# A change to a kernel

A Trainium2 kernel in raw Bass. Each change is traced through the code before it is run; then its result is given, and at the end why.

## The inputs

From the reference program:

~~~python
D_MODEL = 1024
BATCH = 1
SEQ = 128
DEPTH = 2
DEC_BATCH = 1
DEC_SEQ = 512
PAST_LEN = 128
GRID_W = 64
D_CONV = 512
CONV_WIDTH = 31
N_HEADS = 4
HEAD_DIM = 64
V_DIM = 2 * HEAD_DIM
D_QK = N_HEADS * 2 * HEAD_DIM
D_ATTN = N_HEADS * V_DIM
D_MIX = D_CONV + D_ATTN
D_IN = 2 * D_CONV + 2 * D_QK + D_ATTN
N_EXPERTS = 16
EC_FACTOR = 2
D_EXPERT = 1024
ROPE_BASE = 10000.0
ROPE_AXIS = HEAD_DIM // 2
EPS = 1e-6
Q_BLOCK = 128
kernel_name = "hymba_conformer_diffattn_ec_dit_step"
_drawn_inputs = setup_inputs
def setup_inputs(seed: int = 0) -> dict:
    key = jax.random.key(seed)
    ks = jax.random.split(key, 32)
    def nrm(k, shape, scale):
        return jax.random.normal(k, shape, jnp.float32) * scale
    gain = lambda k, shape: 1.0 + nrm(k, shape, 0.01)
    return {
        "x_prompt": nrm(ks[0], (BATCH, SEQ, D_MODEL), 1.0),
        "x_sample": nrm(ks[1], (DEC_BATCH, DEC_SEQ, D_MODEL), 1.0),
        "c": nrm(ks[2], (DEC_BATCH, D_MODEL), 1.0),
        "cache_k": nrm(ks[3], (DEC_BATCH, DEPTH, PAST_LEN, N_HEADS, 2, HEAD_DIM), 1.0),
        "cache_v": nrm(ks[4], (DEC_BATCH, DEPTH, PAST_LEN, N_HEADS, V_DIM), 1.0),
        "c_ctx": nrm(ks[5], (D_MODEL,), 1.0),
        "norm1_g": gain(ks[6], (DEPTH, D_MODEL)),
        "w_mod": nrm(ks[7], (DEPTH, D_MODEL, 6 * D_MODEL), 0.5 * D_MODEL ** -0.5),
        "b_mod": nrm(ks[8], (DEPTH, 6 * D_MODEL), 0.02),
        "w_in": nrm(ks[9], (DEPTH, D_MODEL, D_IN), D_MODEL ** -0.5),
        "conv_w": nrm(ks[10], (DEPTH, CONV_WIDTH, D_CONV), CONV_WIDTH ** -0.5),
        "conv_b": nrm(ks[11], (DEPTH, D_CONV), 0.02),
        "conv_ln_g": gain(ks[12], (DEPTH, D_CONV)),
        "conv_ln_b": nrm(ks[13], (DEPTH, D_CONV), 0.02),
        "lambda_q1": nrm(ks[14], (DEPTH, HEAD_DIM), 0.1),
        "lambda_k1": nrm(ks[15], (DEPTH, HEAD_DIM), 0.1),
        "lambda_q2": nrm(ks[16], (DEPTH, HEAD_DIM), 0.1),
        "lambda_k2": nrm(ks[17], (DEPTH, HEAD_DIM), 0.1),
        "subln_g": gain(ks[18], (DEPTH, V_DIM)),
        "w_out": nrm(ks[19], (DEPTH, D_MIX, D_MODEL), D_MIX ** -0.5),
        "norm2_g": gain(ks[20], (DEPTH, D_MODEL)),
        "w_router": nrm(ks[21], (DEPTH, D_MODEL, N_EXPERTS), D_MODEL ** -0.5),
        "w_gate": nrm(ks[22], (DEPTH, N_EXPERTS, D_MODEL, D_EXPERT), D_MODEL ** -0.5),
        "w_up": nrm(ks[23], (DEPTH, N_EXPERTS, D_MODEL, D_EXPERT), D_MODEL ** -0.5),
        "w_down": nrm(ks[24], (DEPTH, N_EXPERTS, D_EXPERT, D_MODEL), D_EXPERT ** -0.5),
        "final_norm_g": gain(ks[25], (D_MODEL,)),
    }
def setup_inputs(seed=0):
    import zlib
    import numpy as np
    out = dict(_drawn_inputs(seed))
    spreads = {}
    factors = {'norm1_g': 5.74,
     'conv_b': 6.766,
     'conv_ln_g': 8.0,
     'conv_ln_b': 8.0,
     'lambda_k2': 2.717,
     'subln_g': 8.0,
     'norm2_g': 6.4,
     'final_norm_g': 5.554}
    for name, (base, spread) in spreads.items():
        noise = np.random.default_rng([zlib.crc32(name.encode()), seed]).standard_normal(out[name].shape)
        drawn = base * np.exp(spread * noise) if base else spread * noise
        out[name] = __import__('jax').numpy.asarray(drawn.astype(out[name].dtype))
    for name, factor in factors.items():
        out[name] = (out[name] * factor).astype(out[name].dtype)
    return out
~~~

## The kernel

This version passes the check below. Parts that the changes do not touch are left out, as marked.

~~~python
import math
from contextlib import ExitStack
import numpy as np
import concourse.bass as bass
from concourse import mybir
D = 1024
DEPTH = 2
N_CTX, N_LAT, PAST = 128, 512, 128
N_TOK = N_CTX + N_LAT
H, HD = 4, 64
VD = 2 * HD
D_CONV, TAPS = 512, 31
# ... lines 13 to 15 left out
CAP_CTX, CAP_LAT = 2 * N_CTX // EXPERTS, 2 * N_LAT // EXPERTS
CAP = CAP_LAT + CAP_CTX
EPS = 1e-6
P = 128
KD = D // P
TILES = N_TOK // P
CH = D_CONV // P
HALO = TAPS // 2
U_LEN = HALO + N_CTX + HALO + N_LAT + HALO
C_LEN = N_CTX + HALO + N_LAT
LAT0 = N_CTX + HALO
# ... lines 27 to 33 stand in the diff
HALF = P // 2
STRIP = P // 4
PROJ_ORDER = (0, 1, 3, 2, 4)
BLOCKS = 4 * BLK + TILES
# ... lines 38 to 45 left out
ATT = TILES * H
# ... lines 47 to 49 left out
    def __init__(self, sem, per_layer, unit=1):
        self.sem, self.per_layer, self.unit = sem, per_layer, unit
    def at(self, layer, n):
        return self.sem, (n + layer * self.per_layer) * self.unit
def build(nc, x_prompt, x_sample, c, cache_k, cache_v, c_ctx, norm1_g, w_mod, b_mod, w_in, conv_w, conv_b,
# ... lines 55 to 59 left out
    AX = mybir.AxisListType.X
    lam_init = [0.8 - 0.6 * math.exp(-0.3 * l) for l in range(DEPTH)]
    ctx = ExitStack()
    with ctx:
        def sb(name, shape, dt=f32):
            return ctx.enter_context(nc.sbuf_tensor(name, shape, dt))
        def signal(name, per_layer=0, unit=1):
            return Signal(ctx.enter_context(nc.semaphore(name)), per_layer, unit)
# ... lines 68 to 72 left out
        u_gate = sb("u_gate", [P, CH * U_LEN])
        u = u_gate[:, :].rearrange("p (c n) -> p c n", c=CH)
        gate1 = u_gate[:, 0:2 * D].rearrange("p (v n) -> p v n", v=2)
        qk = sb("qk", [P, 2, H, N_TOK])
        q_t, k_t = qk[:, 0], qk[:, 1]
        qk_flat = qk[:, :, :, :].rearrange("p a h n -> p (a h n)")
        picked = qk_flat[0:CAP, 0:2 * D].rearrange("p (b n) -> p b n", b=2)
        added = qk_flat[0:CAP, 2 * D:4 * D].rearrange("p (b n) -> p b n", b=2)
# ... lines 81 to 87 stand in the diff
        silu_g = mix_flat[:, KD * CAP:2 * KD * CAP].rearrange("p (b n) -> p b n", b=2)
        x_tile = sb("x_tile", [P, 2, D])
        x_norm = sb("x_norm", [P, D])
        conv_tmp = sb("conv_tmp", [P, 2, C_LEN])
        key_rows = conv_tmp[:, 0, 0:BANK]
        acc = free_slots[:, 0:CH * C_LEN].rearrange("p (c n) -> p c n", c=CH)
        o = CH * C_LEN
        rope_tmp = free_slots[:, o:o + H * N_LAT].rearrange("p (b n) -> p b n", b=H)
        prob = free_slots[:, o:o + 4 * N_TOK].rearrange("p (b c n) -> p b c n", b=2, c=2)
        a_row = free_slots[:, o + 4 * N_TOK:o + 6 * N_TOK].rearrange("p (b n) -> p b n", b=2)
        a_col = free_slots[:, o + 6 * N_TOK:o + 7 * N_TOK]
        conv_rstd = rope_tmp[:, 0:2, :].rearrange("p b n -> p (b n)")[:, 0:C_LEN]
        gate1_cols = free_slots[:, 0:2 * D].rearrange("p (v k n) -> p v k n", v=2, k=KD)
        gate2_cols = free_slots[:, o + 7 * N_TOK:o + 7 * N_TOK + KD * CAP].rearrange("p (k n) -> p k n", k=KD)
# ... lines 102 to 109 stand in the diff
        past_v = sb("past_v", [P, DEPTH, H * VD])
        gate2 = sb("gate2", [CAP, D])
        scale2_x = sb("scale2_x", [P, KD, CAP])
        shift2_x = sb("shift2_x", [P, KD, CAP])
        ident = sb("ident", [P, P])
        ones = sb("ones", [P, P])
        conv_cols = sb("conv_cols", [P, DEPTH, TAPS * CH])
# ... lines 117 to 128 left out
        neg_lam = sb("neg_lam", [P, DEPTH])
# ... lines 130 to 133 left out
        scale2 = sb("scale2", [P, KD, 2])
        ssq = sb("ssq", [P, TILES + 1])
        mean_sq = sb("mean_sq", [P, TILES + 1])
# ... lines 137 to 146 stand in the diff
        r_max = sb("r_max", [P, 1])
        r_sum = sb("r_sum", [P, 1])
        r_exp = sb("r_exp", [P, EXPERTS])
        aff = sb("aff", [P, EXPERTS])
        pick_space = qk_flat[0:EXPERTS, 4 * D:4 * D + N_TOK + 3 * CAP]
        aff_t = pick_space[:, 0:N_TOK]
        top_v = pick_space[:, N_TOK:N_TOK + CAP]
        top_f = pick_space[:, N_TOK + CAP:N_TOK + 2 * CAP]
# ... lines 155 to 157 left out
        ps = ctx.enter_context(nc.psum_tensor("ps", [P, 8, BANK], f32))
# ... lines 159 to 163 left out
        setup_copied = signal("setup_copied")
# ... lines 165 to 179 left out
        mod2_ready = signal("mod2_ready", 1)
# ... lines 181 to 193 left out
        rope_ready = signal("rope_ready", 2)
# ... lines 195 to 199 left out
        centred = signal("centred", CH)
        squared = signal("squared", CH)
        square_used = signal("square_used", CH)
        conv_std_ready = signal("conv_std_ready", 1)
        conv_normed = signal("conv_normed", CH)
        conv_out_ready = signal("conv_out_ready", 1)
# ... lines 206 to 213 stand in the diff
        a_transposed = signal("a_transposed", ATT)
        a_col_ready = signal("a_col_ready", ATT)
        pv_done = signal("pv_done", ATT)
        o_copied = signal("o_copied", ATT)
# ... lines 218 to 221 left out
        o_mixed = signal("o_mixed", TILES)
# ... lines 223 to 234 left out
        logits_done = signal("logits_done", TILES)
        r_max_ready = signal("r_max_ready", TILES)
# ... lines 237 to 243 stand in the diff
        result_taken = signal("result_taken", 1 + EXPERTS)
        gathered = [signal(f"gathered{b}", EXPERTS // 2, 16) for b in range(2)]
# ... lines 246 to 252 left out
        y_stored = signal("y_stored", unit=16)
        dve_step = signal("dve_step")
# ... lines 255 to 261 stand in the diff
            return 0 if t == 0 else 1
        def mod_slot(l, u):
# ... lines 264 to 274 left out
        def _(sp):
# ... lines 276 to 300 left out
            for l in range(DEPTH):
# ... lines 302 to 316 left out
                for i in range(2, 4):
                    sp.wait_ge(*proj_done.at(l, BLK * (i - 1)))
# ... lines 319 to 332 left out
                for i in range(6):
                    if i < 2:
                        sp.wait_ge(*mod_rows_done.at(l, units - 1 + i))
                    elif i == 2:
                        sp.wait_ge(*pv_done.at(l, ATT))
# ... lines 338 to 348 left out
        def _(pe):
# ... lines 350 to 400 left out
            for l in range(DEPTH):
# ... lines 402 to 442 left out
                if l == 0:
                    past_transposes()
                    pe.wait_ge(*setup_copied.at(0, 1))
                pe.wait_ge(*conv_ready.at(l, CH))
                for c0, c1, bank in ((0, BANK, 0), (BANK, C_LEN, 1)):
                    for j in range(CH):
                        last = nc.tensor.matmul(ps[:, bank, 0:c1 - c0], ones[:], acc[:, j, c0:c1],
                                                start=(j == 0), stop=(j == CH - 1))
                last.then_inc(mean_ready.sem, 1)
                pe.wait_ge(*keys_copied.at(l, 1))
                for j in range(CH):
                    pe.wait_ge(*squared.at(l, j + 1))
                    for c0, c1, bank in ((0, BANK, 2), (BANK, C_LEN, 3)):
                        last = nc.tensor.matmul(ps[:, bank, 0:c1 - c0], ones[:], conv_tmp[:, j % 2, c0:c1],
                                                start=(j == 0), stop=(j == CH - 1))
# ... lines 458 to 508 stand in the diff
                        last = nc.tensor.transpose(ps[:, 2 + 2 * v + k // 4, tokens(k % 4)], gate1_cols[:, v, k, :],
                                                   ident[:])
                last.then_inc(gates_transposed.sem, 1)
                o_transposes(TILES - 1)
# ... lines 513 to 542 left out
                def aff_transpose(i):
# ... lines 544 to 546 left out
                    nc.tensor.transpose(ps[0:EXPERTS, 7, 0:P], aff[:], ident[:]).then_inc(aff_transposed.sem, 1)
                pe.wait_ge(*conv_out_ready.at(l, 1))
                pe.wait_ge(*o_mixed.at(l, TILES))
# ... lines 550 to 588 left out
                def gate_up(e, b):
                    pe.wait_ge(*picked_ready.at(l, e + 1))
                    for i in range(4):
                        pe.wait_ge(*expert_loaded[i].at(l, e + 1))
                        w = ring[:, UNIT_SLOTS[l][i], :].rearrange("p (k n) -> p k n", k=KD)
                        for f in range(BLK):
                            for k in range(KD):
# ... lines 596 to 602 stand in the diff
                    pe.wait_ge(*result_taken.at(l, e + 1))
                    for half in range(2):
                        pe.wait_ge(*expert_loaded[4 + half].at(l, e + 1))
                        pe.wait_ge(*hid_ready.at(l, 2 * e + half + 1))
                        w = ring[:, UNIT_SLOTS[l][4 + half], :].rearrange("p (k n) -> p k n", k=KD // 2)
                        for kk in range(KD // 2):
                            k = half * (KD // 2) + kk
                            for n in range(2):
                                last = nc.tensor.matmul(ps[0:CAP, 4 + n, :], hid[:, k, :],
# ... lines 612 to 618 stand in the diff
                    picked_transposes(r * 2 + 1, 1, r)
                    down(r * 2)
                    gate_up(r * 2 + 1, 1)
                    down(r * 2 + 1)
        @block.scalar
        def _(act):
# ... lines 625 to 635 left out
            def copy_mod_rows(l, u):
# ... lines 637 to 639 left out
                nc.scalar.activation(mod_rows, ps[:, 6, :], ACT.Copy).then_inc(mod_rows_copied.sem, 1)
            for l in range(DEPTH):
                def h_hi(t):
# ... lines 643 to 645 left out
                    for k in range(4, KD):
                        last = nc.scalar.activation(mix[:, k, tokens(t)], ps[:, 2 * (t % 3) + 1, tokens(k - 4)],
                                                    ACT.Identity, scale=scale1[:, l, k, vec(t):vec(t) + 1],
                                                    bias=mod[:, l, k, vec(t):vec(t) + 1])
                    last.then_inc(h_hi_ready.sem, 1)
                for t in range(TILES):
                    act.wait_ge(*tile_loaded[t].at(l, 1))
                    last = nc.scalar.activation(mix_flat[:, t * D:(t + 1) * D], x_all[:, t, :], ACT.Square,
                                               accum_out=ssq[:, t:t + 1])
# ... lines 655 to 659 left out
                if l == 0:
                    act.wait_ge(*lam_summed.at(0, 1))
                    nc.scalar.activation(lam_e[:], lam_e[:], ACT.Exp).then_inc(lam_exped.sem, 1)
                for n in range(4 * BLK):
                    i, b = n // BLK, n % BLK
                    lat, con = ps[:, 2 * (n % 3), :], ps[:, 2 * (n % 3) + 1, 0:N_CTX]
                    act.wait_ge(*proj_done.at(l, n + 1))
                    if i == 0:
                        if b == 0:
                            act.wait_ge(*halo_zero.at(l, 1))
                        nc.scalar.activation(u[:, b, HALO + LAT0:HALO + LAT0 + N_LAT], lat, ACT.Copy)
                        last = nc.scalar.activation(u[:, b, HALO:HALO + N_CTX], con, ACT.Copy)
                    elif i == 1:
                        if b >= 2:
                            act.wait_ge(*glu_ready.at(l, b - 1))
# ... lines 675 to 683 stand in the diff
                for t in range(TILES):
                    n = 4 * BLK + t
                    act.wait_ge(*proj_done.at(l, n + 1))
                    nc.scalar.activation(v_tok[:, t, :], ps[:, 2 * (n % 3), :], ACT.Copy).then_inc(proj_copied.sem, 1)
                    if mod_at(l, n) is not None:
                        copy_mod_rows(l, mod_at(l, n))
                act.wait_ge(*proj_copied.at(l, 4 * BLK + 1))
                act.dma_start(new_cache_v[0, l].rearrange("t h d -> t (h d)"), v_tok[:, 0, :])\
                   .then_inc(cache_stored.sem, 16)
                act.wait_ge(*keys_transposed.at(l, 1))
                act.wait_ge(*glu_ready.at(l, CH))
                nc.scalar.activation(key_rows, ps[:, 6, :], ACT.Copy).then_inc(keys_copied.sem, 1)
# ... lines 696 to 699 left out
                for j in range(CH):
                    act.wait_ge(*centred.at(l, j + 1))
# ... lines 702 to 704 left out
                act.wait_ge(*square_used.at(l, CH))
                act.wait_ge(*rope_ready.at(l, 2))
                nc.scalar.activation(conv_rstd, ps[:, 2:4, :].rearrange("p b n -> p (b n)")[:, 0:C_LEN], ACT.Sqrt,
                                     scale=1.0 / D_CONV, bias=eps[:]).then_inc(conv_std_ready.sem, 1)
                for j in range(CH):
                    act.wait_ge(*conv_normed.at(l, j + 1))
                    for cols, src in ((slice(0, N_CTX), slice(0, N_CTX)), (slice(N_CTX, N_TOK), slice(LAT0, C_LEN))):
                        last = nc.scalar.activation(mix[:, j, cols], acc[:, j, src], ACT.Silu,
                                                    scale=par_cols[:, l, C_LG + j:C_LG + j + 1],
# ... lines 714 to 728 stand in the diff
                    nc.scalar.activation(mix[:, CH:KD, tokens(t)], ps[:, 6, :].rearrange("p (h n) -> p h n", h=H),
                                         ACT.Copy, scale=sub_cols[:, l:l + 1]).then_inc(o_mixed.sem, 1)
# ... lines 731 to 750 stand in the diff
                        last = nc.scalar.activation(gate1[:, v, n * BANK:(n + 1) * BANK], ps[:, 2 + 2 * v + n, :],
                                                    ACT.Copy)
                last.then_inc(gates_ready.sem, 1)
                mix_o(TILES - 1)
                act.wait_ge(*gates_transposed.at(l, 2))
                for n in range(2):
                    last = nc.scalar.activation(gate2[:, n * BANK:(n + 1) * BANK], ps[0:CAP, 4 + n, :], ACT.Copy)
                last.then_inc(gates_ready.sem, 1)
                def unit_rows(i):
# ... lines 760 to 763 left out
                    nc.scalar.activation(x_norm[:], x_tile[:, i % 2, :], ACT.Square,
                                         accum_out=ssq[:, TILES:TILES + 1]).then_inc(ssq2_ready.sem, 1)
# ... lines 766 to 769 left out
                    act.dma_start(x_unit[tokens(OUT_TILES[i]), :], x_norm[:]).then_inc(unit_stored.sem, 16)
                def h2_hi(i):
# ... lines 772 to 775 left out
                    for k in range(4, KD):
                        last = nc.scalar.activation(h2_t[:, k, :], ps[:, 5, tokens(k - 4)], ACT.Identity,
                                                    scale=scale2[:, k, v:v + 1], bias=mod[:, l, 3 * KD + k, v:v + 1])
                    last.then_inc(h2_hi_ready.sem, 1)
                def router_exp(i):
                    act.wait_ge(*r_max_ready.at(l, i + 1))
                    nc.scalar.activation(r_exp[:], ps[:, 6, 0:EXPERTS], ACT.Exp, bias=r_max[:],
                                         accum_out=r_sum[:]).then_inc(r_exp_ready.sem, 1)
# ... lines 784 to 799 left out
            for t in range(TILES):
                act.wait_ge(*tile_loaded[t].at(DEPTH, 1))
                last = nc.scalar.activation(mix_flat[:, t * D:(t + 1) * D], x_all[:, t, :], ACT.Square,
                                               accum_out=ssq[:, t:t + 1])
            last.then_inc(ssq_ready.sem, 1)
            for t in range(TILES):
                act.wait_ge(*y_ready.at(0, t + 1))
                dst = y_prompt[0] if t == 0 else y_sample[0, (t - 1) * P:t * P, :]
                act.dma_start(dst, x_all[:, t, :]).then_inc(y_stored.sem, 16)
# ... lines 809 to 811 left out
        def _(dve):
            steps = [0]
            def step(ins):
                ins.then_inc(dve_step.sem, 1)
                steps[0] += 1
                return steps[0]
            def own(n):
                dve.wait_ge(dve_step.sem, n)
# ... lines 820 to 828 left out
            def setup_lambda():
                dve.wait_ge(*misc_loaded.at(0, 4 * DEPTH + 3 * DEPTH + 2))
                own(step(nc.vector.tensor_tensor(lam_prod, lam_rows[:, :, 0:4:2, :], lam_rows[:, :, 1:4:2, :], ALU.mult)))
                nc.vector.tensor_reduce(lam_e[:], lam_prod, AX, ALU.add).then_inc(lam_summed.sem, 1)
            def setup_attention():
                dve.wait_ge(*past_transposed.at(0, 1))
                own(step(nc.vector.tensor_copy(past_k_t[:].rearrange("p l h n -> p l (h n)"), ps[:, 2:2 + DEPTH, :])))
                dve.wait_ge(*lam_exped.at(0, 1))
                for l in range(DEPTH):
                    nc.vector.tensor_scalar(neg_lam[:, l:l + 1], lam_e[:, l, 1:2], lam_e[:, l, 0:1], -lam_init[l],
# ... lines 839 to 848 stand in the diff
                def take_mod(at, layer, units):
                    lo, n = units[0] * BLK, len(units) * BLK
                    bias = par_cols[:, layer, C_BMOD + lo:C_BMOD + lo + n].unsqueeze(2).to_broadcast([P, n, 2])
                    src = ps[:, 7, 2 * at * BLK:2 * (at * BLK + n)].rearrange("p (n v) -> p n v", v=2)
                    return nc.vector.tensor_tensor(mod[:, layer, lo:lo + n, :], src, bias, ALU.add)
                def gain(dst, layer, q, at):
# ... lines 855 to 858 left out
                nc.vector.tensor_scalar(mean_sq[:, 0:TILES], ssq[:, 0:TILES], 1.0 / D, EPS,
                                        ALU.mult, ALU.add).then_inc(mean_sq_ready.sem, 1)
# ... lines 861 to 879 left out
                for b in range(CH):
                    dve.wait_ge(*proj_copied.at(l, BLK + b + 1))
                    for ucol, col, n in ((HALO, 0, N_CTX), (HALO + LAT0, LAT0, N_LAT)):
                        dst = u[:, b, ucol:ucol + n]
                        last = nc.vector.tensor_tensor(dst, dst, conv_tmp[:, b % 2, col:col + n], ALU.mult)
                    last.then_inc(glu_ready.sem, 1)
                dve.wait_ge(*glu_ready.at(l, CH))
                done = [0] * CH
                def taps(t0, t1):
                    for t in range(t0, t1):
                        for j in range(CH):
# ... lines 891 to 896 left out
                            else:
                                own(done[j])
                                ins = nc.vector.scalar_tensor_tensor(acc[:, j, :], src, w, acc[:, j, :],
# ... lines 900 to 904 left out
                def rotate(i):
                    x = (k_t, q_t)[i][:, :, N_CTX:N_TOK]
                    for h in range(H):
                        dve.wait_ge(*proj_copied.at(l, (2 + i) * BLK + h + 1))
# ... lines 909 to 913 left out
                    nc.vector.tensor_tensor(x, x, rope_tmp, ALU.add).then_inc(rope_ready.sem, 1)
# ... lines 915 to 917 left out
                dve.wait_ge(*rope_ready.at(l, 1))
# ... lines 919 to 931 left out
                for j in range(CH):
                    nc.vector.scalar_tensor_tensor(acc[:, j, :], mean, -1.0 / D_CONV, acc[:, j, :],
                                                   ALU.mult, ALU.add).then_inc(centred.sem, 1)
# ... lines 935 to 945 left out
                last.then_inc(mod2_ready.sem, 1)
                def spread_gates():
                    dve.wait_ge(*conv_out_ready.at(l, 1))
                    for v in range(2):
                        nc.vector.tensor_copy(gate1_cols[:, v],
                                              mod[:, l, 2 * KD:3 * KD, v:v + 1].to_broadcast([P, KD, P]))
                    g2 = mod[:, l, 5 * KD:6 * KD, :]
                    nc.vector.tensor_copy(gate2_cols[:, :, 0:CAP_LAT], g2[:, :, 1:2].to_broadcast([P, KD, CAP_LAT]))
                    nc.vector.tensor_copy(gate2_cols[:, :, CAP_LAT:CAP],
# ... lines 955 to 971 stand in the diff
                    own(step(nc.vector.tensor_reduce(o_ss[:, b, :], o_sq[:], AX, ALU.add)))
                    nc.vector.tensor_scalar(o_ss[:, b, :], o_ss[:, b, :], 1.0 / VD, EPS, ALU.mult, ALU.add)\
                      .then_inc(o_mean_sq_ready.sem, 1)
                def o_scale(t):
                    b = t % 2
                    dve.wait_ge(*o_rstd_ready.at(l, t + 1))
                    nc.vector.tensor_tensor(o_tok[:, b], o_tok[:, b],
                                            o_rstd[:, b, :].unsqueeze(2).to_broadcast([P, H, VD]), ALU.mult)\
# ... lines 980 to 1013 stand in the diff
                def x2(i):
                    dve.wait_ge(*out_done.at(l, i + 1))
# ... lines 1016 to 1019 left out
                    own(step(nc.vector.tensor_tensor(out_tmp, y, gate1[:, vec(OUT_TILES[i]), :], ALU.mult)))
# ... lines 1021 to 1023 left out
                def mean_square(i):
                    dve.wait_ge(*ssq2_ready.at(l, i + 1))
                    nc.vector.tensor_scalar(mean_sq[:, TILES:TILES + 1], ssq[:, TILES:TILES + 1], 1.0 / D, EPS,
                                            ALU.mult, ALU.add).then_inc(mean_sq2_ready.sem, 1)
# ... lines 1028 to 1040 left out
                def affinity(i):
                    dve.wait_ge(*r_exp_ready.at(l, i + 1))
                    own(step(nc.vector.reciprocal(r_sum[:], r_sum[:])))
                    nc.vector.tensor_scalar(aff[:], r_exp[:], r_sum[:], None, ALU.mult).then_inc(aff_ready.sem, 1)
# ... lines 1045 to 1085 left out
                top_rounds(slice(0, N_CTX), CAP_LAT, range(CAP_CTX // 8))
                own(step(nc.vector.tensor_copy(top_f, top_i)))
                nc.vector.tensor_scalar_add(top_f[:, 0:CAP_LAT], top_f[:, 0:CAP_LAT], float(N_CTX))\
                  .then_inc(top_ready.sem, 1)
                dve.wait_ge(*top_transposed.at(l, 1))
                nc.vector.tensor_copy(row_idx[:], ps[0:CAP, 4, 0:EXPERTS])
                nc.vector.tensor_copy(gsel[:], ps[0:CAP, 5, 0:EXPERTS]).then_inc(result_taken.sem, 1)
# ... lines 1093 to 1099 stand in the diff
                    nc.vector.tensor_tensor(dst, src, sc, ALU.mult).then_inc(picked_scaled.sem, 1)
                    dve.wait_ge(*picked_scaled.at(l, e + 1))
                    nc.vector.tensor_tensor(dst, dst, sh, ALU.add).then_inc(picked_ready.sem, 1)
                def gated_hidden(e):
                    for half in range(2):
                        dve.wait_ge(*expert_used.at(l, e * 6 + (2 * half + 2)))
                        dve.wait_ge(*silu_ready.at(l, e * 2 + half + 1))
                        nc.vector.tensor_tensor(hid[:, half * BLK:(half + 1) * BLK, :],
                                                silu_g[:, half, :].rearrange("p (f n) -> p f n", f=BLK),
                                                halves(2 * half + 1), ALU.mult).then_inc(hid_ready.sem, 1)
# ... lines 1110 to 1128 left out
            for t in range(TILES):
                nc.vector.scalar_tensor_tensor(x_all[:, t, :], x_all[:, t, :], rstd[:, t:t + 1], gain_rows,
                                               ALU.mult, ALU.mult).then_inc(y_ready.sem, 1)
        @block.gpsimd
        def _(pool):
            steps = [0]
            def step(ins):
                ins.then_inc(pool_step.sem, 1)
                steps[0] += 1
                return steps[0]
            def own(n):
                pool.wait_ge(pool_step.sem, n)
            def inv_sqrt(dst, src, ready):
                nc.gpsimd.tensor_tensor(dst, src, neg_half[:, 0:src.shape[1]], ALU.pow).then_inc(ready.sem, 1)
# ... lines 1143 to 1149 left out
            def load_x(dst, l, t, loaded):
                src = input_rows(t) if l == 0 else x_res[tokens(t), :]
                pool.dma_start(dst, src).then_inc(loaded.sem, 16)
# ... lines 1153 to 1165 left out
            for l in range(DEPTH):
# ... lines 1167 to 1176 left out
                for i in range(2):
                    load_x(x_tile[:, i, :], l, OUT_TILES[i], x_loaded[i])
# ... lines 1179 to 1200 stand in the diff
                    pool.dma_start(x_res[tokens(OUT_TILES[i]), :], x_tile[:, b, :])\
                        .then_inc(residual_written[b].sem, 16)
# ... lines 1203 to 1274 left out
~~~

## The check

Each version is built for the chip and then run in the instruction-level simulator with its race detector on. The run must end, and the outputs must be finite and agree with the reference within bounds. A version can fail by a data race, a semaphore race, a deadlock, NaN or inf, wrong values, a read of memory that it has not written, or a refusal by the build. The simulator fills memory that was never written with NaN and refuses most reads of bytes that still belong to an earlier tile.

## Change 1, to the kernel above

~~~diff
--- before.py
+++ after.py
@@ -27,7 +27,7 @@
 BANK = 512
 UNIT = KD * BANK
 SLOTS = 6
-CAP_W = 96
+MAP_STEP = BANK + 3 * P
 MOD_ORDER = (0, 1, 2, 3, 4, 5, 10, 11, 6, 7, 8, 9)
 MOD_FIRST = 4
 BLK = BANK // P
@@ -81,7 +81,7 @@
         v_sb = sb("v_sb", [P, TILES * BANK])
         v_tok = v_sb[:, :].rearrange("p (t n) -> p t n", t=TILES)
         h2_t = v_sb[:, 0:D].rearrange("p (k n) -> p k n", k=KD)
-        picked_t = v_sb[:, D:D + 2 * KD * CAP_W].rearrange("p (b k n) -> p b k n", b=2, k=KD)
+        picked_t = v_sb[:, D:D + 2 * KD * CAP].rearrange("p (b k n) -> p b k n", b=2, k=KD)
         x_all = qk_flat.rearrange("p (t n) -> p t n", t=TILES)
         mix_flat = mix[:, :, :].rearrange("p k n -> p (k n)")
         hid = mix_flat[:, 0:KD * CAP].rearrange("p (k n) -> p k n", k=KD)
@@ -102,8 +102,6 @@
         assert o + 7 * N_TOK + KD * CAP <= 2 * UNIT and 2 * D <= o
         o_tok = sb("o_tok", [P, 2, H, VD])
         o_sq = conv_tmp[:, 1, 0:BANK].rearrange("p (h n) -> p h n", h=H)
-        q_pad = sb("q_pad", [P, 2, 2, P])
-        map_scale = sb("map_scale", [P, 2])
         cos_sb = sb("cos_sb", [P, N_LAT])
         sin_sb = sb("sin_sb", [P, N_LAT])
         past_k_t = sb("past_k_t", [P, DEPTH, H, PAST])
@@ -137,10 +135,9 @@
         rstd = sb("rstd", [P, TILES + 1])
         neg_half = sb("neg_half", [P, TILES])
         eps = sb("eps", [P, 1])
-        neg_max = sb("neg_max", [P, 2, 2, 2])
         neg_m = sb("neg_m", [P, 2, 2])
-        row_sum = sb("row_sum", [P, 2, 2, 2])
-        row_r = sb("row_r", [P, 2, 2])
+        row_sum = sb("row_sum", [P, 2, 2])
+        row_r = sb("row_r", [P, 3, 2])
         row_c = sb("row_c", [P, 2])
         o_ss = sb("o_ss", [P, 2, H])
         o_rstd = sb("o_rstd", [P, 2, H])
@@ -206,8 +203,8 @@
         gate_cols_ready = signal("gate_cols_ready", 1)
         gates_transposed = signal("gates_transposed", 2)
         gates_ready = signal("gates_ready", 2)
-        q_padded = signal("q_padded", ATT)
         scores_done = signal("scores_done", ATT)
+        shared_bank_done = signal("shared_bank_done", ATT - H)
         neg_m_ready = signal("neg_m_ready", ATT)
         probs_ready = signal("probs_ready", ATT)
         a_ready = signal("a_ready", ATT)
@@ -237,7 +234,6 @@
         r_exp_ready = signal("r_exp_ready", TILES)
         aff_ready = signal("aff_ready", TILES)
         aff_transposed = signal("aff_transposed", TILES)
-        padding_zero = signal("padding_zero", 1)
         aff_copied = signal("aff_copied", TILES)
         top_ready = signal("top_ready", 1)
         top_transposed = signal("top_transposed", 1)
@@ -255,7 +251,13 @@
         pool_step = signal("pool_step")
         block = ctx.enter_context(nc.Block())
         def halves(bank):
-            return ps[:, bank, 0:BLK * CAP_W].rearrange("p (f n) -> p f n", f=BLK)[:, :, 0:CAP]
+            return ps[:, bank, 0:BLK * CAP].rearrange("p (f n) -> p f n", f=BLK)
+        def score_rows(s):
+            at = 3 * (s % 2) * BANK
+            flat = ps[:, :, :].rearrange("p b n -> p (b n)")
+            if s < H:
+                return flat[:, at:at + 4 * BANK].rearrange("p (m n) -> p m n", m=2)[:, :, 0:N_CTX]
+            return flat[:, at:at + 2 * MAP_STEP].rearrange("p (m n) -> p m n", m=2)[:, :, 0:N_TOK]
         def tokens(t):
             return slice(t * P, (t + 1) * P)
         def vec(t):
@@ -458,51 +460,67 @@
                     last.then_inc(square_used.sem, 1)
                 def scores(s):
                     t, h = s // H, s % H
-                    b0 = 3 * (s % 2)
-                    pe.wait_ge(*q_padded.at(l, s + 1))
                     if s >= 2:
                         pe.wait_ge(*probs_ready.at(l, s - 1))
-                    for m in range(2):
-                        q = q_pad[:, s % 2, m, :]
-                        if t > 0:
-                            nc.tensor.matmul(ps[:, b0 + m, :], q, k_t[:, h, N_CTX:N_TOK], start=True, stop=True)
-                        keys = past_k_t[:, l, h, :] if t > 0 else k_t[:, h, 0:N_CTX]
-                        last = nc.tensor.matmul(ps[:, b0 + 2, tokens(m)], q, keys, start=True, stop=True)
+                    q = [q_t[m * HD:(m + 1) * HD, h, tokens(t)] for m in range(2)]
+                    k = [k_t[m * HD:(m + 1) * HD, h, :] for m in range(2)]
+                    dst = score_rows(s)
+                    if t == 0:
+                        for m in range(2):
+                            last = nc.tensor.matmul(dst[:, m, :], q[m], k[m][:, 0:N_CTX], start=True, stop=True)
+                    else:
+                        past = [past_k_t[m * HD:(m + 1) * HD, l, h, :] for m in range(2)]
+                        nc.tensor.matmul(dst[:, 1, 0:P], q[1], k[1][:, N_CTX:2 * P], start=True, stop=True)\
+                          .then_inc(shared_bank_done.sem, 1)
+                        nc.tensor.matmul(dst[:, 0, 0:N_LAT], q[0], k[0][:, N_CTX:N_TOK], start=True, stop=True)
+                        nc.tensor.matmul(dst[:, 1, P:N_LAT], q[1], k[1][:, 2 * P:N_TOK], start=True, stop=True)
+                        nc.tensor.matmul(dst[:, 1, N_LAT:N_TOK], q[1], past[1], start=True, stop=True)
+                        pe.wait_ge(*shared_bank_done.at(l, s - H + 1))
+                        last = nc.tensor.matmul(dst[:, 0, N_LAT:N_TOK], q[0], past[0], start=True, stop=True)
                     last.then_inc(scores_done.sem, 1)
+                def transposes(s):
+                    if s > H and s % H == 3:
+                        pe.wait_ge(*o_mixed.at(l, s // H))
+                    pe.wait_ge(*a_ready.at(l, s + 1))
+                    for j in range(1 if s < H else TILES):
+                        if j == 4:
+                            pe.wait_ge(*o_copied.at(l, s))
+                        dst = ps[:, 6, tokens(j)] if j < 4 else ps[:, 7, 0:P]
+                        last = nc.tensor.transpose(dst, a_row[:, s % 2, tokens(j)], ident[:])
+                    last.then_inc(a_transposed.sem, 1)
+                def values(s):
+                    t, h = s // H, s % H
+                    pe.wait_ge(*a_col_ready.at(l, s + 1))
+                    if s > 0:
+                        pe.wait_ge(*o_copied.at(l, s))
+                    n = 1 if t == 0 else TILES
+                    for j in range(n):
+                        if t == 0:
+                            vals = v_tok[:, 0, tokens(h)]
+                        else:
+                            vals = v_tok[:, j + 1, tokens(h)] if j < 4 else past_v[:, l, tokens(h)]
+                        last = nc.tensor.matmul(ps[:, 7, tokens(1)], a_col[:, tokens(j)], vals,
+                                                start=(j == 0), stop=(j == n - 1))
+                    last.then_inc(pv_done.sem, 1)
                 def o_transposes(t):
                     pe.wait_ge(*o_normed.at(l, t + 1))
                     for h in range(H):
                         last = nc.tensor.transpose(ps[:, 6, tokens(h)], o_tok[:, t % 2, h, :], ident[:])
                     last.then_inc(o_transposed.sem, 1)
+                pe.wait_ge(*centred.at(l, CH))
                 pe.wait_ge(*conv_std_ready.at(l, 1))
-                pe.wait_ge(*mod2_ready.at(l, 1))
+                pe.wait_ge(*rope_ready.at(l, 2))
                 scores(0)
                 scores(1)
                 for s in range(ATT):
-                    t, h = s // H, s % H
-                    pe.wait_ge(*a_ready.at(l, s + 1))
-                    if s > 0:
-                        pe.wait_ge(*o_copied.at(l, s))
-                    if t > 0 and h == 2:
-                        pe.wait_ge(*o_mixed.at(l, t))
-                    tiles = range(1) if t == 0 else range(TILES)
-                    for j in tiles:
-                        dst = ps[:, 6, tokens(j)] if j < 4 else ps[:, 7, 0:P]
-                        last = nc.tensor.transpose(dst, a_row[:, s % 2, tokens(j)], ident[:])
-                    last.then_inc(a_transposed.sem, 1)
                     if s + 2 < ATT:
                         scores(s + 2)
-                    pe.wait_ge(*a_col_ready.at(l, s + 1))
-                    for j in tiles:
-                        if t == 0:
-                            vals = v_tok[:, 0, tokens(h)]
-                        else:
-                            vals = v_tok[:, j + 1, tokens(h)] if j < 4 else past_v[:, l, tokens(h)]
-                        last = nc.tensor.matmul(ps[:, 7, 2 * P:3 * P], a_col[:, tokens(j)], vals,
-                                                start=(j == 0), stop=(j == len(tiles) - 1))
-                    last.then_inc(pv_done.sem, 1)
-                    if t > 0 and h == 1:
-                        o_transposes(t - 1)
+                    if s > 0:
+                        values(s - 1)
+                    if s > H and s % H == 3:
+                        o_transposes(s // H - 1)
+                    transposes(s)
+                values(ATT - 1)
                 pe.wait_ge(*gate_cols_ready.at(l, 1))
                 for v in range(2):
                     for k in range(KD):
@@ -596,7 +614,7 @@
                                 for c in range(2):
                                     o = f * P + c * HALF
                                     last = nc.tensor.matmul(
-                                        ps[c * HALF:(c + 1) * HALF, i, f * CAP_W:(f + 1) * CAP_W], w[:, k, o:o + HALF],
+                                        ps[c * HALF:(c + 1) * HALF, i, f * CAP:(f + 1) * CAP], w[:, k, o:o + HALF],
                                         picked_t[:, b, k, :], start=(k == 0), stop=(k == KD - 1))
                         last.then_inc(expert_used.sem, 1)
                 def down(e):
@@ -612,7 +630,6 @@
                                                         w[:, kk, n * BANK:(n + 1) * BANK],
                                                         start=(k == 0), stop=(k == KD - 1))
                         last.then_inc(expert_used.sem, 1)
-                pe.wait_ge(*padding_zero.at(l, 1))
                 with pe.Fori(0, EXPERTS // 2) as r:
                     picked_transposes(r * 2, 0, r)
                     gate_up(r * 2, 0)
@@ -675,9 +692,9 @@
                         nc.scalar.activation(conv_tmp[:, b % 2, LAT0:C_LEN], lat, ACT.Sigmoid)
                         last = nc.scalar.activation(conv_tmp[:, b % 2, 0:N_CTX], con, ACT.Sigmoid)
                     else:
-                        dst = k_t if i == 2 else q_t
-                        nc.scalar.activation(dst[:, b, N_CTX:N_TOK], lat, ACT.Copy)
-                        last = nc.scalar.activation(dst[:, b, 0:N_CTX], con, ACT.Copy)
+                        dst, scale = (k_t, 1.0) if i == 2 else (q_t, HD ** -0.5)
+                        nc.scalar.activation(dst[:, b, N_CTX:N_TOK], lat, ACT.Copy, scale=scale)
+                        last = nc.scalar.activation(dst[:, b, 0:N_CTX], con, ACT.Copy, scale=scale)
                     last.then_inc(proj_copied.sem, 1)
                     if mod_at(l, n) is not None:
                         copy_mod_rows(l, mod_at(l, n))
@@ -714,15 +731,12 @@
                                                     bias=par_cols[:, l, C_LB + j:C_LB + j + 1])
                 last.then_inc(conv_out_ready.sem, 1)
                 def exps(s):
-                    t, b0, b = s // H, 3 * (s % 2), s % 2
+                    t, b = s // H, s % 2
+                    n = N_TOK if t > 0 else N_CTX
                     act.wait_ge(*neg_m_ready.at(l, s + 1))
                     for m in range(2):
-                        if t > 0:
-                            nc.scalar.activation(prob[:, b, m, 0:N_LAT], ps[:, b0 + m, :], ACT.Exp,
-                                                 bias=neg_m[:, b, m:m + 1], accum_out=row_sum[:, b, 0, m:m + 1])
-                        at = N_LAT if t > 0 else 0
-                        last = nc.scalar.activation(prob[:, b, m, at:at + P], ps[:, b0 + 2, tokens(m)], ACT.Exp,
-                                                    bias=neg_m[:, b, m:m + 1], accum_out=row_sum[:, b, 1, m:m + 1])
+                        last = nc.scalar.activation(prob[:, b, m, 0:n], score_rows(s)[:, m, :], ACT.Exp,
+                                                    bias=neg_m[:, b, m:m + 1], accum_out=row_sum[:, b, m:m + 1])
                     last.then_inc(probs_ready.sem, 1)
                 def mix_o(t):
                     act.wait_ge(*o_transposed.at(l, t + 1))
@@ -731,20 +745,16 @@
                 exps(0)
                 exps(1)
                 for s in range(ATT):
-                    t, h = s // H, s % H
+                    n = N_TOK if s >= H else N_CTX
+                    if s > H and s % H == 3:
+                        mix_o(s // H - 1)
                     act.wait_ge(*a_transposed.at(l, s + 1))
                     if s > 0:
                         act.wait_ge(*pv_done.at(l, s))
-                    if t > 0:
-                        nc.scalar.activation(a_col[:, 0:N_LAT], ps[:, 6, :], ACT.Copy)
-                        last = nc.scalar.activation(a_col[:, N_LAT:N_TOK], ps[:, 7, 0:P], ACT.Copy)
-                    else:
-                        last = nc.scalar.activation(a_col[:, 0:P], ps[:, 6, 0:P], ACT.Copy)
-                    last.then_inc(a_col_ready.sem, 1)
+                    nc.scalar.activation(a_col[:, 0:n], ps[:, 6:8, :].rearrange("p b n -> p (b n)")[:, 0:n], ACT.Copy)\
+                      .then_inc(a_col_ready.sem, 1)
                     if s + 2 < ATT:
                         exps(s + 2)
-                    if t > 0 and h == 1:
-                        mix_o(t - 1)
                 act.wait_ge(*gates_transposed.at(l, 1))
                 for v in range(2):
                     for n in range(2):
@@ -839,10 +849,6 @@
                                             ALU.subtract, ALU.add)
                     last = nc.vector.tensor_scalar(sub_cols[:, l:l + 1], par_cols[:, l, C_SUB:C_SUB + 1],
                                                    1.0 - lam_init[l], None, ALU.mult)
-                own(step(last))
-                own(step(nc.vector.memset(map_scale[:], 0.0)))
-                for m in range(2):
-                    last = nc.vector.memset(map_scale[m * HD:(m + 1) * HD, m:m + 1], HD ** -0.5)
                 last.then_inc(setup_copied.sem, 1)
             setup_columns()
             for l in range(DEPTH):
@@ -955,17 +961,9 @@
                                           g2[:, :, 0:1].to_broadcast([P, KD, CAP_CTX]))\
                       .then_inc(gate_cols_ready.sem, 1)
                 def row_max(s):
-                    t, b0, b = s // H, 3 * (s % 2), s % 2
                     dve.wait_ge(*scores_done.at(l, s + 1))
-                    tail = ps[:, b0 + 2, 0:2 * P].rearrange("p (m n) -> p m n", m=2)
-                    if t > 0:
-                        nc.vector.tensor_reduce(neg_max[:, b, 0, :], ps[:, b0:b0 + 2, :], AX, ALU.max, negate=True)
-                        own(step(nc.vector.tensor_reduce(neg_max[:, b, 1, :], tail, AX, ALU.max, negate=True)))
-                        nc.vector.tensor_tensor(neg_m[:, b, :], neg_max[:, b, 0, :], neg_max[:, b, 1, :], ALU.min)\
-                          .then_inc(neg_m_ready.sem, 1)
-                    else:
-                        nc.vector.tensor_reduce(neg_m[:, b, :], tail, AX, ALU.max, negate=True)\
-                          .then_inc(neg_m_ready.sem, 1)
+                    nc.vector.tensor_reduce(neg_m[:, s % 2, :], score_rows(s), AX, ALU.max, negate=True)\
+                      .then_inc(neg_m_ready.sem, 1)
                 def o_norm(t):
                     b = t % 2
                     own(step(nc.vector.tensor_tensor(o_sq[:], o_tok[:, b], o_tok[:, b], ALU.mult)))
@@ -980,34 +978,32 @@
                       .then_inc(o_normed.sem, 1)
                 def take_o(s):
                     dve.wait_ge(*pv_done.at(l, s + 1))
-                    nc.vector.tensor_scalar(o_tok[:, (s // H) % 2, s % H, :], ps[:, 7, 2 * P:3 * P],
-                                            row_r[:, s % 2, 0:1], None, ALU.mult)\
+                    nc.vector.tensor_scalar(o_tok[:, (s // H) % 2, s % H, :], ps[:, 7, tokens(1)],
+                                            row_r[:, s % 3, 0:1], None, ALU.mult)\
                       .then_inc(o_copied.sem, 1)
                     if s % H == H - 1:
                         dve.wait_ge(*o_copied.at(l, s + 1))
                         o_norm(s // H)
                 row_max(0)
                 row_max(1)
-                spread_gates()
                 for s in range(ATT):
-                    t, b = s // H, s % 2
-                    n = N_TOK if t > 0 else N_CTX
-                    total = row_sum[:, b, 1, :]
+                    b = s % 2
+                    n = N_TOK if s >= H else N_CTX
                     dve.wait_ge(*probs_ready.at(l, s + 1))
-                    if t > 0:
-                        own(step(nc.vector.tensor_tensor(total, row_sum[:, b, 0, :], total, ALU.add)))
-                    own(step(nc.vector.reciprocal(row_r[:, b, :], total)))
-                    own(step(nc.vector.scalar_tensor_tensor(row_c[:, b:b + 1], total[:, 0:1], neg_lam[:, l:l + 1],
-                                                            row_r[:, b, 1:2], ALU.mult, ALU.mult)))
+                    own(step(nc.vector.reciprocal(row_r[:, s % 3, :], row_sum[:, b, :])))
+                    own(step(nc.vector.scalar_tensor_tensor(row_c[:, b:b + 1], row_sum[:, b, 0:1], neg_lam[:, l:l + 1],
+                                                            row_r[:, s % 3, 1:2], ALU.mult, ALU.mult)))
                     nc.vector.scalar_tensor_tensor(a_row[:, b, 0:n], prob[:, b, 1, 0:n], row_c[:, b:b + 1],
                                                    prob[:, b, 0, 0:n], ALU.mult, ALU.add)\
                       .then_inc(a_ready.sem, 1)
+                    if s + 2 < ATT:
+                        row_max(s + 2)
+                    if s > 0:
+                        take_o(s - 1)
                     if s > H and s % H == 1:
                         o_scale(s // H - 1)
-                    if s > 0:
-                        take_o(s - 1)
-                    if s + 2 < ATT:
-                        row_max(s + 2)
+                    if s == H:
+                        spread_gates()
                 take_o(ATT - 1)
                 o_scale(TILES - 1)
                 out_tmp = conv_tmp[:, :, :].rearrange("p b n -> p (b n)")[:, 0:D]
@@ -1093,7 +1089,7 @@
                 dve.wait_ge(*result_taken.at(l, 1))
                 def modulate_picked(e, b):
                     dve.wait_ge(*picked_transposed.at(l, e + 1))
-                    dst = picked_t[:, b, :, 0:CAP].rearrange("p (a k) n -> p a k n", a=2)
+                    dst = picked_t[:, b].rearrange("p (a k) n -> p a k n", a=2)
                     src = ps[:, 6:8, 0:4 * CAP].rearrange("p a (k n) -> p a k n", k=4)
                     sc = scale2_x[:].rearrange("p (a k) n -> p a k n", a=2)
                     sh = shift2_x[:].rearrange("p (a k) n -> p a k n", a=2)
@@ -1179,22 +1175,8 @@
                 def o_inv_sqrt(t):
                     pool.wait_ge(*o_mean_sq_ready.at(l, t + 1))
                     inv_sqrt(o_rstd[:, t % 2, :], o_ss[:, t % 2, :], o_rstd_ready)
-                if l == 0:
-                    pool.wait_ge(*setup_copied.at(0, 1))
-                pool.wait_ge(*rope_ready.at(l, 2))
-                for s in range(ATT):
-                    t, h, b = s // H, s % H, s % 2
-                    if s >= 2:
-                        pool.wait_ge(*scores_done.at(l, s - 1))
-                    for m in range(2):
-                        last = nc.gpsimd.tensor_scalar(q_pad[:, b, m, :], q_t[:, h, tokens(t)],
-                                                       map_scale[:, m:m + 1], None, ALU.mult)
-                    last.then_inc(q_padded.sem, 1)
-                    if s > H and s % H == H - 1:
-                        o_inv_sqrt(s // H - 1)
-                o_inv_sqrt(TILES - 1)
-                pool.wait_ge(*pv_done.at(l, ATT))
-                nc.gpsimd.memset(picked_t[:, :, :, CAP:CAP_W], 0.0).then_inc(padding_zero.sem, 1)
+                for t in range(TILES):
+                    o_inv_sqrt(t)
                 for i in range(TILES):
                     b = i % 2
                     pool.wait_ge(*x2_ready.at(l, i + 1))
~~~

### Trace

1. The hunks in order.
- `CAP_W` gives way to `MAP_STEP = 512 + 384 = 896`.
- `picked_t` shrinks to width `CAP` = 80; `q_pad`, `map_scale`, `neg_max` go.
- `row_sum` becomes [P,2,2], `row_r` [P,3,2].
- `q_padded` and `padding_zero` go; `shared_bank_done` (16 per layer) is added.
- `halves` uses `CAP`; `score_rows(s)` is a flat PSUM view.
- PE: `scores` uses 64-row slices of `q_t`, `k_t`; new `transposes`, `values` (output `ps[:, 7, tokens(1)]`); entry waits `centred`, `conv_std_ready`, `rope_ready`; `mod2_ready` wait dropped; loop reordered.
- `gate_up` stride `CAP`; `padding_zero` wait dropped.
- ACT: q scaled at copy; one Exp per map; one `a_col` copy over banks 6:8; `mix_o` moved.
- DVE: `map_scale` setup and `own(step(last))` dropped; one reduce in `row_max`; `row_r` slot `s % 3`; loop reordered; `spread_gates` at s = 4.
- Pool: padding loop and memset dropped.

2. Geometry of `score_rows`. For s < 4 the maps are 1024 apart: banks 0 and 2 (even s), 3 and 5 (odd s). For s ≥ 4 and `at` = 0, map 0 is 0..639 (bank 0, bank 1 columns 0..127). Map 1 is 896..1535 (bank 1 columns 384..511, bank 2). `dst[:, 1, P:N_LAT]` is 1024..1407 and `dst[:, 1, N_LAT:N_TOK]` is 1408..1535, both inside bank 2. Odd s shifts by three banks and ends at 3071, the end of bank 5. Every matmul output lies in one bank. Both maps order keys as 512 latent then 128 past, matching `values`.

3. Do two row tiles write one bank together? Map 0 uses partitions 0..63 and map 1 uses 64..127. The Trainium skill, PSUM — Partial Sum Buffer, says different row tiles must not access one bank at once and software must order them. Only bank 1 (or 4) is shared. The map-1 matmul increments `shared_bank_done` itself, and the map-0 write waits for `s - H + 1`: 1 at s = 4, 16 at s = 19, 17 at layer 1, s = 4. Reuse in `scores(s)` of the banks of s - 2, including bank 2 from s = 2 to s = 4, follows `probs_ready(s - 1)`. Each group is a single `start=True` matmul, so cleared bits lose no sum. The pair is ordered.

4. Deadlock by hand. PE trip s: `scores(s+2)` needs ACT `exps(s)`, issued in ACT trip s−2. `values(s-1)` needs `a_col_ready(s)` from ACT trip s−1 and `o_copied(s-1)`, which is `take_o(s-2)` in DVE trip s−1. `transposes(s)` needs `a_ready(s+1)` from DVE trip s and `o_copied(s)` from `take_o(s-1)`. DVE trip s, after `a_row`, runs `row_max(s+2)`, fed by the first item of PE trip s, then `take_o(s-1)`, fed by the second. At s = 7 `o_transposes(0)` needs `o_scale(0)` from DVE trip 5, which needs Pool `o_inv_sqrt(0)` after `o_norm(0)` in trip 4. `mix_o(0)` heads ACT trip 7 and needs only `o_transposes(0)`. At the end, tiles 0..3 are mixed at s = 7, 11, 15, 19 and tile 4 after the loop. No cycle appears.

5. Bank 7. PE writes columns 0..127 (transpose j = 4) and 128..255 (`values`). DVE `take_o(s-1)` reads before the j = 4 transpose through `o_copied(s)`. `values(s)` waits on `a_col_ready(s+1)`, so the ACT copy is finished, and on `o_copied(s)`. Can ACT's copy s meet `take_o(s-1)` in bank 7? For s ≥ 4 it follows `a_transposed(s+1)`, hence `o_copied(s)`. For s < 4, n = 128 touches bank 6 only. `take_o(s)` follows `pv_done(s+1)`, hence the copy. The printed `aff_transpose` keeps to columns 0..127.

6. Bank 6. `transposes(s)` follows the wait `a_col_ready(s)` in `values(s-1)`, so the earlier copy has been read. `o_transposes` stands behind the same wait, and `transposes(s)` at h = 3 waits on `o_mixed(s // H)`. `a_col` is rewritten after `pv_done(s)`. All three users take turns.

7. SBUF slots.
- `a_row[b]` is rewritten in DVE trip s after `take_o(s-2)` waited on `pv_done(s-1)`. That count follows `a_col_ready(s-1)` and so the transposes of s−2.
- `exps(s+2)` overwrites `prob[b]` and `row_sum[b]` after `a_transposed(s+1)`, which follows `a_ready(s+1)`.
- `neg_m[b]` is rewritten after DVE's `probs_ready(s+1)` wait.
- `row_r[s % 3]` was last read by `take_o(s-3)` in trip s−2. DVE trip s waits on `probs_ready(s+1)`, from `exps(s)`, after `a_transposed(s-1)`, after `o_copied(s-2)` for s ≥ 6. For s = 3..5 the order is DVE's own queue plus the `own` waits of trip s−1.
- `o_tok[0]`: `o_transposes(0)` in PE trip 7 reads it; `take_o(8)` follows `pv_done(9)` from PE trip 9, which follows `o_mixed(1)`.
- `o_rstd[0]` is rewritten by Pool for t = 2 after `o_norm(2)` in trip 12, long after `o_scale(0)`.

8. Dropped waits. `q_padded` carried `rope_ready(2)` and `setup_copied`; PE now waits on the first directly and on the second at l = 0. Without `own(step(last))`, `setup_copied` hangs on the last `tensor_scalar`, which reads `par_cols`; `past_k_t` keeps its own `own(step(...))`. `padding_zero` ordered only the removed memset. `modulate_picked` writes all 80 columns of `picked_t` before `picked_ready`, so nothing unwritten is read.

9. The `mod2_ready` wait. Does `take_mod` still read bank 7 (`ps[:, 7, ...]`) when PE first writes it? That write is `values(0)`, after `a_col_ready(1)`, `a_transposed(1)`, `a_ready(1)`. The increment at line 946 precedes DVE's attention loop, and `own` waits lie between, so `a_ready(1)` comes later. The score banks are another matter: `centred(CH)` covers the `mean` reads of banks 0 and 1, and `conv_std_ready` covers banks 2 and 3. Lines 935 to 945 are left out, so which banks they read is not known; the printed `take_mod` uses bank 7 only.

10. `prob` aliases `rope_tmp` and `conv_rstd`. `exps(0)` comes after ACT's `conv_normed(CH)` and `rope_ready(2)` waits, as before. `spread_gates` at s = 4 waits on `conv_out_ready`, long since met, and `gate2_cols` starts at `o + 7*N_TOK`, past `a_col`.

11. Legality and values. Operands start at partitions 0 and 64, both tile positions named in the Trainium skill, TensorE: Matmul & The Clock Gate. The reduce and Exp read across a bank boundary; the Trainium skill, Advanced Engine Details and Errata, allows several banks in one instruction. Scaling q by 0.125 before the rotation is exact and linear. `q_t` is the i = 3 projection and k keeps scale 1.0, so the cached keys are unchanged. Softmax over one 640-wide row replaces the merged max and sum. SBUF use shrinks.

12. Weighing. No fault was followed to a failure. The riskiest new access is the map-0 past matmul into the shared bank, closed by `pe.wait_ge(*shared_bank_done.at(l, s - H + 1))`. Residual risk lies in the dropped `mod2_ready` wait against unprinted lines and in orders resting on DVE's queue alone, both of which would show as a data race. The forecast is a pass.

Verdict before the run: it passes the check (chance of passing: 72 in 100).

### Result

The version passed the check. It also gave the right result on a Trainium2 chip.

## Why change 1 passed

A near version failed with a data race:

~~~text
RaceCondition: Single-core race (core 0)
WRITE(row_r) without proper synchronization with prior op READ(row_r) which is DVE instruction #214, but this WRITE is only synchronized with DVE instructions through #211.
Prior Instruction I-5126 : DVE TensorScalarPtr wait:S[pv_done]>=1 out=[dt.float32@o_tok_set:[[1024, 128], [1, 128]]] in=[dt.float32@ps_set+3712:[[4096, 128], [1, 128]], dt.float32@row_r_set:[[4, 128], [1, 1]]] op0=AluOpType.mult reverse0=False op1=AluOpType.bypass reverse1=False apply_transpose=False is_tensor_scalar_addr=False is_scalar_tensor_tensor=False is_tensor_tensor_scan=False negate_second_output=False  update:S[o_copied]++1
[cut]
~~~

From that version to this one:

~~~diff
--- before.py
+++ after.py
@@ -138,5 +138,5 @@
         neg_m = sb("neg_m", [P, 2, 2])
         row_sum = sb("row_sum", [P, 2, 2])
-        row_r = sb("row_r", [P, 2, 2])
+        row_r = sb("row_r", [P, 3, 2])
         row_c = sb("row_c", [P, 2])
         o_ss = sb("o_ss", [P, 2, H])
@@ -980,5 +980,5 @@
                     dve.wait_ge(*pv_done.at(l, s + 1))
                     nc.vector.tensor_scalar(o_tok[:, (s // H) % 2, s % H, :], ps[:, 7, tokens(1)],
-                                            row_r[:, s % 2, 0:1], None, ALU.mult)\
+                                            row_r[:, s % 3, 0:1], None, ALU.mult)\
                       .then_inc(o_copied.sem, 1)
                     if s % H == H - 1:
@@ -991,7 +991,7 @@
                     n = N_TOK if s >= H else N_CTX
                     dve.wait_ge(*probs_ready.at(l, s + 1))
-                    own(step(nc.vector.reciprocal(row_r[:, b, :], row_sum[:, b, :])))
+                    own(step(nc.vector.reciprocal(row_r[:, s % 3, :], row_sum[:, b, :])))
                     own(step(nc.vector.scalar_tensor_tensor(row_c[:, b:b + 1], row_sum[:, b, 0:1], neg_lam[:, l:l + 1],
-                                                            row_r[:, b, 1:2], ALU.mult, ALU.mult)))
+                                                            row_r[:, s % 3, 1:2], ALU.mult, ALU.mult)))
                     nc.vector.scalar_tensor_tensor(a_row[:, b, 0:n], prob[:, b, 1, 0:n], row_c[:, b:b + 1],
                                                    prob[:, b, 0, 0:n], ALU.mult, ALU.add)\
~~~

The reordered DVE loop keeps `take_o(s - 1)` as the last reader of `row_r`, but moves it behind `row_max(s + 2)`. With two slots, `take_o(0)` reads slot 0 at the end of trip 1 (trips 0 and 1 have no `o_scale` or `spread_gates`), and trip 2 opens with `nc.vector.reciprocal(row_r[:, b, :], ...)` into slot 0. The message's prior instruction is `take_o(0)`: it waits `pv_done>=1`, reads `ps_set+3712` (7·512 + 128) and `row_r` at offset 0. The write is likely that reciprocal; its line is cut. Its one wait, `probs_ready(3)`, comes from `exps(2)`, which follows only `a_transposed(1)` and `neg_m_ready(3)`, and neither follows `o_copied(1)`.

The rule comes from the message: for this pair, a DVE write after a DVE read needs a wait or an explicit drain, and queue order does not count. The Trainium skill, VectorE: DVE Perf Modes, measures same-engine read-after-write only, so harm on the chip is not shown (not run).

With `row_r[:, s % 3, :]`, trip s overwrites what `take_o(s-3)` read in trip s−2. Trip s−1 has two `own(step(...))` waits on later DVE instructions in between, and the check accepts that order. The kernel before the change carried this order through PE's `pe.wait_ge(*o_copied.at(l, s))` ahead of `scores(s + 2)`, whose `scores_done` the `row_max(s + 2)` after `take_o(s - 1)` awaited; `scores(s + 2)` no longer stands behind that wait, and `row_max(s + 2)` now comes before `take_o(s - 1)`.

The trace in hindsight. Step 7 decided it: its `row_r[s % 3]` item found the reader `take_o(s-3)` in trip s−2 and the `own` waits of trip s−1. Step 12 ranked the shared score bank as the riskiest access; the near run points at `row_r` instead, and the `shared_bank_done` wait was not tested by removal (not run). Step 9 rested on left-out lines after the `centred` increments, and step 5 on the partly left-out `aff_transpose`. The pass settles, for the check, the dropped `mod2_ready` wait and the DVE orders closed by `own` waits. The near run shows that DVE queue order alone, which step 7 listed beside those waits, does not suffice.

To carry over. When a raw Bass loop is reordered so that a small rotating buffer such as `row_r` is read late in a trip, find for each slot, between that read and the next write, a semaphore wait that covers that read or an explicit drain, even when both are on VectorE. Also check whether a cross-engine chain that used to supply this order went away with the reordering.
